# A change to a kernel

A Trainium2 kernel in raw Bass. Each change is traced through the code before it is run; then its result is given, and at the end why.

## The inputs

From the reference program:

~~~python
D_MODEL = 1024
BATCH = 1
SEQ = 512
DEPTH = 1
CTX_LEN = 256
GRID_W = 64
ROPE_BASE = 10000.0
NORM_EPS = 1e-6
DA_HEADS = 4
DA_QK_DIM = 64
DA_V_DIM = 2 * DA_QK_DIM
DA_WIDTH = DA_HEADS * DA_V_DIM
Q_BLOCK = 128
GLA_HEADS = 4
GLA_K_DIM = 64
GLA_V_DIM = 128
GLA_WIDTH = GLA_HEADS * GLA_V_DIM
GLA_GATE_RANK = 16
GLA_GATE_TAU = 16.0
GLA_CHUNK = 64
MIX_WIDTH = DA_WIDTH + GLA_WIDTH
IN_PROJ_SIZES = (DA_HEADS * 2 * DA_QK_DIM, DA_HEADS * 2 * DA_QK_DIM, DA_WIDTH,
                 GLA_HEADS * GLA_K_DIM, GLA_HEADS * GLA_K_DIM, GLA_WIDTH, GLA_WIDTH,
                 GLA_GATE_RANK, GLA_GATE_RANK)
IN_PROJ_DIM = sum(IN_PROJ_SIZES)
N_GROUPS = 4
EXPERTS_PER_GROUP = 8
N_EXPERTS = N_GROUPS * EXPERTS_PER_GROUP
TOP_K = 2
EXPERT_HIDDEN = 512
DISPATCH_BLOCK = 128
DEPTH_2 = 2
D_FF = 2816
FFN_RES_SCALE = 0.5
A_HEADS = 8
A_HEAD_DIM = 64
A_PATTERNS = ((128, 1), (512, 4), (2048, 16))
A_BLOCK = 128
B_HEADS = 4
B_HEAD_DIM = 128
B_CONV = 4
B_CHUNK = 64
C_GROUPS = 4
def setup_inputs(seed=0):
    out = dict(first_inputs(seed))
    for name, value in second_inputs(seed + 1).items():
        if name != "x":
            out[name + "_2"] = value
    return out
def setup_inputs(seed=0):
    import zlib
    import numpy as np
    out = dict(_drawn_inputs(seed))
    spreads = {}
    factors = {'norm_mix_g': 3.892,
     'da_lambda': 6.947,
     'da_subln_g': 36.155,
     'gla_gate_b': 3.247,
     'gla_norm_g': 8.0,
     'router_group_b': 44.168,
     'router_expert_b': 29.824,
     'odd_conv_b_2': 3.826,
     'odd_d_skip_2': 9.578,
     'norm_ffn_g': 8.0}
    for name, (base, spread) in spreads.items():
        noise = np.random.default_rng([zlib.crc32(name.encode()), seed]).standard_normal(out[name].shape)
        drawn = base * np.exp(spread * noise) if base else spread * noise
        out[name] = jnp.asarray(drawn.astype(out[name].dtype))
    for name, factor in factors.items():
        out[name] = (out[name] * factor).astype(out[name].dtype)
    return out
~~~

## The kernel

This version passes the check below. Parts that the changes do not touch are left out, as marked.

~~~python
from contextlib import ExitStack
import numpy as np
import concourse.bass as bass
from concourse import mybir
from concourse.alu_op_type import AluOpType as ALU
F32 = mybir.dt.float32
F32R = mybir.dt.float32r
I32 = mybir.dt.int32
U32 = mybir.dt.uint32
ACT = mybir.ActivationFunctionType
AX = mybir.AxisListType
P = 128
BANK = 512
EPS = 1e-6
D = 1024
KD = D // P
SEQ = 512
CTX = 256
NT = SEQ // P
NC = CTX // P
ALL = NT + NC
CHUNK = 64
NEG = -1e30
RES = 0.5
class Stage(ExitStack):
# ... lines 26 to 28 left out
    def sb(self, name, shape, dt=F32, side=None):
        return self.enter_context(self.nc.sbuf_tensor(f"{self.name}_{name}", shape, dt, side=side))
    def sem(self, name):
        sem = self.enter_context(self.nc.semaphore(f"{self.name}_{name}"))
        self.sems.append(sem.num)
        return sem
    def block(self):
        return self.enter_context(self.nc.Block())
    def __exit__(self, *error):
        done = super().__exit__(*error)
# ... lines 39 to 49 left out
    def link(ins):
        count[0] += 1
        ins.then_inc(sem, 1)
        eng.wait_ge(sem, count[0])
    return link
def constants():
    p = np.arange(P)[:, None]
    f = np.arange(P)[None, :]
    same = (p // CHUNK) == (f // CHUNK)
    parts = {
# ... lines 60 to 74 left out
    parts["half_incl"] = np.where(j <= i, 0.0, NEG)
    parts["half_strict"] = np.where(j < i, 0.0, NEG)
    parts["iota"] = np.broadcast_to(np.arange(64.0)[None, :], (P, 64))
# ... lines 78 to 83 left out
        blocks.append(np.where(times > 0, np.log(np.maximum(times, 1)), NEG))
    parts["windows"] = np.concatenate(blocks, axis=1)
    tok = np.arange(SEQ)
    pos = np.stack([tok // 64, tok % 64], axis=-1).astype(np.float32)
    inv = np.power(np.float32(10000.0), -np.arange(16, dtype=np.float32) / np.float32(16))
# ... lines 89 to 94 stand in the diff
        at[name] = (cols, a.shape[1])
        cols += a.shape[1]
        data.append(a)
    return np.concatenate(data, axis=1), at
CONST_DATA, CONST_AT = constants()
RESIDENT = min(CONST_AT[name][0] for name in ("windows", "rope"))
class Core:
    def __init__(self, nc, args, es):
# ... lines 103 to 105 left out
        self.gains = es.enter_context(nc.sbuf_tensor("norm_gain_cols", [P, 2 * 6 * KD], F32))
        self.rs = es.enter_context(nc.sbuf_tensor("x_inverse_rms", [P, NT], F32))
        self.ps = es.enter_context(nc.psum_tensor("psum_banks", [P, 8, BANK], F32))
# ... lines 109 to 112 left out
    def c(self, name):
        at, n = CONST_AT[name]
        assert at + n <= RESIDENT
        return self.table[:, at:at + n]
    def late_constant(self, stack, name):
        at, n = CONST_AT[name]
        to = stack.enter_context(self.nc.sbuf_tensor(f"const_{name}", [P, n], F32))
        return to[:], (to[:], self.a["const_table"][:, at:at + n])
    def norm_gain(self, layer, n):
        at = (layer * 6 + n) * KD
# ... lines 123 to 128 left out
        block = s.block()
        @block.sync
        def _(sp):
            for dst, src in loads:
                sp.dma_start(dst, src, allow_slow_non_contiguous=True).then_inc(loaded, 16)
            sp.wait_ge(loaded, 16 * len(loads))
MOD_COLS = 2 * D
MOD_BLOCKS = MOD_COLS // BANK
MOD_GROUPS = 6 * D // MOD_COLS
MOD_RING = 8
STRIP = 32
def entry(k, mod_rows, h):
    nc, a = k.nc, k.a
    with Stage(nc, "entry") as s:
        cond, act = s.sb("cond", [P, 2, KD]), s.sb("act", [P, 2, KD])
        bias = s.sb("bias", [P, MOD_GROUPS, BANK])
        first, rest = s.sb("first", [P, BANK]), s.sb("rest", [P, MOD_GROUPS - 1, BANK])
        cols = s.sb("cols", [P, MOD_BLOCKS, P])
# ... lines 147 to 156 left out
        turned, high_ok, whole_ok, low_ok = (s.sem(n) for n in ("turned", "high_ok", "whole_ok", "low_ok"))
        block = s.block()
        wv = a["w_ada"][0].rearrange("(p k) n -> p k n", k=KD)
        rows = [ctx[:, t, :] for t in range(NC)] + [k.x[:, t, :] for t in range(NT)]
# ... lines 161 to 167 left out
        def scale(r, i):
# ... lines 169 to 186 left out
        def _(pe):
# ... lines 188 to 201 left out
                last = nc.tensor.transpose(k.ps[:, 3, c * P:(c + 1) * P], first[:, c * P:(c + 1) * P], k.c("ident"))
            last.then_inc(cols_mm, 1)
            pe.wait_ge(xn_v, ALL // 2)
            pe.wait_ge(xn_s, ALL // 2)
# ... lines 206 to 209 left out
                    last = nc.tensor.transpose(k.ps[:, 4 + n % TURN_BANKS, t * P:(t + 1) * P], xn[:, at + t, i * P:(i + 1) * P], k.c("ident"))
# ... lines 211 to 213 left out
        def _(eng):
# ... lines 215 to 235 left out
            for n, (r, i, at, tiles) in enumerate(jobs):
                eng.wait_ge(turned, n + 1)
                to = h.high[:, i, at * P:(at + tiles) * P]
                nc.scalar.activation(to, k.ps[:, 4 + n % TURN_BANKS, 0:tiles * P], ACT.Identity, bias=shift(r, i),
                                     scale=scale(r, i)).then_inc(high_ok, 1)
# ... lines 241 to 282 left out
        block = s.block()
# ... lines 284 to 320 left out
def turn(k, name, jobs, tiles, ahead=()):
    nc = k.nc
    cols = tiles * P
    split = isinstance(jobs[0][1], Split)
    with Stage(nc, name) as s:
        turned, out_v, out_s = s.sem("turned"), s.sem("out_v"), s.sem("out_s")
# ... lines 327 to 329 left out
        block = s.block()
        @block.sync
        def _(sp):
            load_ahead(sp, ahead, ahead_in)
# ... lines 334 to 343 left out
                    last = nc.tensor.transpose(k.ps[:, i % 8, t * P:(t + 1) * P], src, k.c("ident"))
# ... lines 345 to 378 left out
CHUNK_COLS = 256
class Conv:
    def __init__(self, taps, bias, at, tiles, view=lambda x: x):
        self.taps, self.bias, self.at, self.tiles, self.view = taps, bias, at, tiles, view
# ... lines 383 to 386 left out
def first_chunk(raw, w_dram, first=0):
    return [(raw[:], w_dram.rearrange("(k p) n -> p k n", p=P)[:, :, first:first + CHUNK_COLS])]
def project(k, name, x, w_dram, parts, raw=None, k_tiles=KD, also=(), apart=0):
# ... lines 390 to 393 left out
    with Stage(nc, name) as s:
# ... lines 395 to 407 left out
        block = s.block()
# ... lines 409 to 468 left out
        def run(eng, odd, split, convolve):
            free = free_s if odd else free_v
            split(0, 0, None)
            for part in walk:
                U = len(part.units)
# ... lines 474 to 501 left out
        def _(eng):
# ... lines 503 to 507 left out
            def convolve(part, c, u):
# ... lines 509 to 515 left out
                nc.scalar.activation(part.dest(c, part.units[u]), part.conv.view(acc[:, u, :]), ACT.Silu,
                                     bias=part.conv.shift(tile)).then_inc(silu_ok, 1)
# ... lines 518 to 537 left out
def by_tokens(dst, at=0):
    return lambda c, unit: dst[:, unit[1], bass.ds(c * CHUNK_COLS + at, CHUNK_COLS)]
def token_units(tiles):
    return [("tokens", t) for t in range(tiles)]
def by_features(dst):
    per = CHUNK_COLS // P
# ... lines 544 to 546 left out
DA_H, DA_QK, DA_V = 4, 64, 128
GLA_H, GLA_K, GLA_V, RANK = 4, 64, 128, 16
GLA_QK = GLA_H * GLA_K
TAU = 16.0
KEYS = SEQ + CTX
N_CH = KEYS // CHUNK
CTX_CH = CTX // CHUNK
# ... lines 554 to 563 left out
        for half, (u, w) in enumerate(((x1, x2), (x2, x1))):
# ... lines 565 to 567 left out
        for half, op in enumerate((ALU.subtract, ALU.add)):
            ops.tensor_tensor(xv[:, :, :, half, :], scratch(a, half), scratch(b, half), op).then_inc(turned, 1)
def gates(k, h, w_in, w2, gate_b, g, rotated, table):
    nc = k.nc
    first = 3 * 512 + 2 * GLA_QK + 2 * 512
    with Stage(nc, "gates") as s:
# ... lines 574 to 581 left out
        tiles = list(enumerate(rotated))
        turns = [(s.sb(f"rope_a{n}", [P, 2, 512]), s.sb(f"rope_b{n}", [P, 2, 512]),
                  s.sem(f"rope_products{n}"), s.sem(f"rope_ok{n}")) for n in range(2)]
        block = s.block()
        @block.gpsimd
        def _(pool):
            rope(k, pool, nc.gpsimd, table, tiles[0:2], *turns[0])
        @block.sync
        def _(sp):
            sp.wait_ge(cleared, 2)
            sp.dma_start(raw[:, :, 0:2 * RANK],
                         w_in.rearrange("(k p) n -> p k n", p=P)[:, :, first:first + 2 * RANK]).then_inc(w_in_sem, 16)
            for d in range(2):
                cols = slice(d * GLA_QK, (d + 1) * GLA_QK)
                sp.dma_start(w2b[d * RANK:(d + 1) * RANK, cols], w2[d]).then_inc(w_in_sem, 16)
                sp.dma_start(w2b[2 * RANK:2 * RANK + 1, cols], gate_b[d:d + 1, :]).then_inc(w_in_sem, 16)
# ... lines 598 to 626 left out
        def _(eng):
            eng.wait_ge(w_in_sem, 80)
            nc.scalar.activation(w.high[:], raw[:], ACT.Copy).then_inc(w_high, 1)
            for t in range(ALL):
                eng.wait_ge(zmm, t + 1)
                nc.scalar.activation(g[:, t, :], k.ps[:, 2 + t, :], ACT.Copy).then_inc(zc, 1)
            eng.wait_ge(nab, ALL)
            nc.scalar.activation(na[:], na[:], ACT.Exp).then_inc(exped, 1)
            eng.wait_ge(exped, 1)
            nc.scalar.activation(na[:], na[:], ACT.Ln, bias=1.0).then_inc(lg, 1)
def gla_prepare(k, d, pair, g, qk_t, q_dec, k_inv, k_end_t, decay):
    nc = k.nc
    tri = k.c("tri_bwd" if d else "tri_fwd")
    end = 0 if d else CHUNK - 1
    with Stage(nc, f"gla_prep{d}{pair}") as s:
# ... lines 642 to 645 left out
        block = s.block()
# ... lines 647 to 649 left out
        def _(pe):
            for t in range(ALL):
                at = 0 if t < NC else 1
                col = (t - (NC if at else 0)) * P
# ... lines 654 to 658 left out
        def _(eng):
            eng.wait_ge(mm, 1)
            nc.scalar.activation(b[:, 0:CTX], k.ps[:, 0, 0:CTX], ACT.Copy, scale=1.0 / TAU).then_inc(bc, 1)
            nc.scalar.activation(b[:, CTX:KEYS], k.ps[:, 1, 0:SEQ], ACT.Copy, scale=1.0 / TAU).then_inc(bc, 1)
            eng.wait_ge(bc, 2)
            nc.scalar.activation(e_q[:], b[:, CTX:KEYS], ACT.Exp).then_inc(ee, 1)
            nc.scalar.activation(e_k[:], b[:, CTX:KEYS], ACT.Exp, scale=-1.0).then_inc(ee, 1)
            nc.scalar.activation(decay.unsqueeze(2), ends, ACT.Exp).then_inc(ee, 1)
            eng.wait_ge(dd, 1)
            nc.scalar.activation(diff[:], diff[:], ACT.Exp).then_inc(ee, 1)
        @block.vector
        def _(v):
# ... lines 671 to 676 left out
            nc.vector.tensor_tensor(k_inv, qk_t[:, 2 + pair, CTX:KEYS], e_k[:], ALU.mult).then_inc(out, 1)
            v.wait_ge(ee, 4)
            nc.vector.tensor_tensor(k_end_t, qk_t[:, 2 + pair, :], diff[:], ALU.mult).then_inc(out, 1)
def gla_states(k, d, k_end, vals, decay, states):
    nc = k.nc
    order = scan_order(d)
    with Stage(nc, f"gla_state{d}") as s:
        mm, chain = s.sem("mm"), s.sem("chain")
        cleared = s.sem("cleared")
        block = s.block()
        @block.tensor
        def _(pe):
            for n, c in enumerate(order[:-1]):
                t, half = divmod(c, 2)
# ... lines 691 to 701 left out
        def _(v):
            for pair in range(2):
                nc.vector.memset(states[pair][:, 0, :], 0.0).then_inc(chain, 1)
            for n, c in enumerate(order[:-1]):
                v.wait_ge(mm, n + 1)
                v.wait_ge(chain, 2 * n + 2)
                for pair in range(2):
                    nc.vector.scalar_tensor_tensor(out=states[pair][:, n + 1, :], in0=states[pair][:, n, :],
                                                   scalar=decay[pair][:, c:c + 1], in1=k.ps[:, n % 8, pair * P:(pair + 1) * P],
                                                   op0=ALU.mult, op1=ALU.add).then_inc(chain, 1)
def scan_order(d):
# ... lines 713 to 780 stand in the diff
    with Stage(nc, "diff_attn") as s:
        p = s.sb("p", [P, 2, 2, KEYS])
# ... lines 783 to 789 stand in the diff
        small, lam_ok, lam_exp = s.sem("small"), s.sem("lam_sums"), s.sem("lam_exp")
        score, biased, soft = s.sem("score"), s.sem("bias"), s.sem("soft")
        comb, turned, a_in, pv, outc = s.sem("combined"), s.sem("turned"), s.sem("a_t_in"), s.sem("pv"), s.sem("out")
        block = s.block()
        @block.gpsimd
        def _(pool):
            nc.gpsimd.memset(zeros[:], 0.0).then_inc(zeros_ok, 1)
        @block.sync
        def _(sp):
            groups = zeroed.rearrange("(g t p) d -> g p t d", p=P, t=3)
            sp.wait_ge(zeros_ok, 1)
# ... lines 801 to 861 stand in the diff
            for i in range(2):
                link(nc.vector.tensor_tensor(prod[:, i, :], lam_rows[:, 2 * i, :], lam_rows[:, 2 * i + 1, :], ALU.mult))
            for i in range(2):
                nc.vector.tensor_reduce(lam[:, i:i + 1], prod[:, i, :], AX.X, ALU.add).then_inc(lam_ok, 1)
            v.wait_ge(lam_exp, 1)
            link(nc.vector.tensor_tensor(lam[:, 0:1], lam[:, 3:4], lam[:, 2:3], ALU.subtract))
            link(nc.vector.tensor_scalar(lam[:, 0:1], lam[:, 0:1], lambda_init, None, ALU.subtract))
            def maxima(u):
# ... lines 870 to 893 stand in the diff
def norm_heads(k, name, x, groups, width, mult=None, eps=EPS):
    nc = k.nc
    with Stage(nc, name) as s:
        sq = s.sb("sq", [P, groups, width])
        ss, rs = s.sb("ss", [P, groups]), s.sb("rs", [P, groups])
        squared, chain, root = s.sem("squared"), s.sem("chain"), s.sem("root")
        block = s.block()
        @block.scalar
        def _(eng):
            nc.scalar.activation(sq[:], x, ACT.Square).then_inc(squared, 1)
            eng.wait_ge(chain, 2)
            nc.scalar.activation(rs[:], ss[:], ACT.Sqrt).then_inc(root, 1)
# ... lines 906 to 919 left out
        done = s.sem("done")
        block = s.block()
        @block.scalar
        def _(eng):
            for x in parts:
                nc.scalar.activation(x, x, ACT.Silu).then_inc(done, 1)
# ... lines 926 to 929 left out
        block = s.block()
        @block.vector
        def _(v):
            link = in_order(v, chain)
            factor = gain.unsqueeze(1).to_broadcast([P, NT, D])
            link(nc.vector.tensor_tensor(y, y, factor, ALU.mult))
            link(nc.vector.tensor_tensor(k.x[:], k.x[:], y, ALU.add))
def first_mixer(k, es, mod_rows):
    nc, a = k.nc, k.a
    w_in = a["w_in"][0]
    q_dec = [[None] * 2 for _ in range(2)]
    outer = es.enter_context(ExitStack())
    def sb(stack, name, shape):
        return stack.enter_context(nc.sbuf_tensor(name, shape, F32))
    with ExitStack() as st:
        h_t = split_sb(st, nc, "h_t", [P, KD, KEYS], side="right")
        entry(k, mod_rows, h_t)
        tok = sb(outer, "tok", [P, ALL, 5 * 512])
# ... lines 948 to 959 stand in the diff
    gla_v = tok[:, :, 3 * 512:4 * 512]
    with ExitStack() as st:
        q_t, k_t = sb(st, "q_t", [P, DA_H, SEQ]), sb(st, "k_t", [P, DA_H, KEYS])
# ... lines 963 to 969 stand in the diff
                       k.expert_rows)
    with ExitStack() as st:
        q_dec, k_inv, k_end, states, decay = ([], [], [], [], [])
        for d in range(2):
            q_dec.append([sb(st, f"q_dec{d}{i}", [P, SEQ]) for i in range(2)])
            k_inv.append([sb(st, f"k_inv{d}{i}", [P, SEQ]) for i in range(2)])
            states.append([sb(st, f"states{d}{i}", [P, N_CH, GLA_V]) for i in range(2)])
        for d in range(2):
            with ExitStack() as st2:
                k_end = [sb(st2, f"k_end{d}{i}", [P, ALL, P]) for i in range(2)]
                decay = [sb(st2, f"decay{d}{i}", [P, N_CH]) for i in range(2)]
                k_end_t = [sb(st2, f"k_end_t{d}{i}", [P, KEYS]) for i in range(2)]
                for i in range(2):
                    gla_prepare(k, d, i, g, qk_t, q_dec[d][i][:], k_inv[d][i][:], k_end_t[i][:], decay[i][:])
# ... lines 984 to 990 stand in the diff
               [(y[:, :, 512:1024], gate_r)])
    with ExitStack() as st:
        y_t = split_sb(st, nc, "mix_t", [P, KD, SEQ])
        raw = sb(st, "w_out_chunk", [P, KD, CHUNK_COLS])
        proj = tok[:, 0:NT, 0:D]
# ... lines 996 to 1010 left out
        done = s.sem("done")
        block = s.block()
        @block.vector
        def _(v):
            for scale, gain in pairs:
                nc.vector.scalar_tensor_tensor(out=scale, in0=scale, scalar=1.0, in1=gain, op0=ALU.add,
                                               op1=ALU.mult).then_inc(done, 1)
# ... lines 1018 to 1020 left out
        done = s.sem("done")
        block = s.block()
        @block.vector
        def _(v):
            nc.vector.tensor_scalar(x, x, factor, None, ALU.mult).then_inc(done, 1)
GROUPS, PER_GROUP = 4, 8
N_E = GROUPS * PER_GROUP
TOP = 2
HID = 512
ROWS = 64
# ... lines 1031 to 1033 left out
PIECES = 3
HT = HID // P
def narrow_projection(k, name, h, w_rows, bias, n, out):
    nc = k.nc
    with Stage(nc, name) as s:
# ... lines 1039 to 1041 left out
        mm, lt_ok, turned = s.sem("mm"), s.sem("biased"), s.sem("turned")
        block = s.block()
# ... lines 1044 to 1051 left out
                last = nc.tensor.transpose(k.ps[:, 1, t * n:(t + 1) * n], lt[:, t * P:(t + 1) * P], k.c("ident")[0:n, 0:n])
            last.then_inc(turned, 1)
        @block.scalar
        def _(eng):
            nc.scalar.activation(w.high[:], w_rows[:], ACT.Copy).then_inc(w_high, 1)
        @block.vector
        def _(v):
# ... lines 1059 to 1061 left out
            nc.vector.tensor_scalar(lt[:], k.ps[0:n, 0, :], bias, None, ALU.add).then_inc(lt_ok, 1)
            v.wait_ge(turned, 1)
            nc.vector.tensor_copy(out, k.ps[:, 1, 0:NT * n].rearrange("p (t n) -> p t n", t=NT))
def route(k, logits, weights, dest, block_e):
    nc = k.nc
    with Stage(nc, "route") as s:
# ... lines 1068 to 1076 left out
        both, pos = small("both", NT, N_E), small("pos", NT, N_E)
# ... lines 1078 to 1082 left out
        first = s.sb("first", [P, N_E])
# ... lines 1084 to 1089 left out
        block = s.block()
        @block.scalar
        def _(eng):
            eng.wait_ge(ready, 1)
            nc.scalar.activation(ge[:], ge[:], ACT.Exp).then_inc(exps, 1)
            eng.wait_ge(ready, 2)
            nc.scalar.activation(top[1][:], top[1][:], ACT.Exp).then_inc(exps, 1)
        @block.tensor
        def _(pe):
            pe.wait_ge(both_ok, 1)
            rhs = both[:].rearrange("p t e -> p (t e)")
            nc.tensor.matmul(k.ps[:, 0, 0:NT * N_E], k.c("before"), rhs, start=True, stop=True)
            nc.tensor.matmul(k.ps[:, 1, 0:NT * N_E], k.c("ones"), rhs, start=True, stop=True).then_inc(mm, 1)
# ... lines 1103 to 1175 left out
        block = s.block()
# ... lines 1177 to 1188 left out
        block = s.block()
        @block.gpsimd
        def _(pool):
            for n in range(NT * TOP):
                pool.indirect_dma_start(out=rows[:, n, :], out_offset=None, in_=table,
                                        in_offset=bass.IndirectOffsetOnAxis(ap=dest[:, n:n + 1], axis=0)).then_inc(loaded, 16)
            pool.wait_ge(loaded, 16 * NT * TOP)
# ... lines 1196 to 1198 left out
    w, rows = weights[n % PIECES], (KD, KD, HT)[n % PIECES]
# ... lines 1200 to 1203 left out
        block = s.block()
        @block.sync
        def _(sp):
            for n in range(2):
                piece_load(sp, ring, n, (0, 1), weights, k.experts_in)
def experts(k, name, start, units, block_e, table, ring, weights):
    nc = k.nc
    R = 4
# ... lines 1212 to 1217 left out
    with Stage(nc, name) as s:
# ... lines 1219 to 1226 left out
        block = s.block()
# ... lines 1228 to 1230 left out
        def _(sp):
# ... lines 1232 to 1238 left out
            with if_used(sp):
                load_x(0)
                load_x(1)
                for u in range(units):
                    pair = pair_of(u)
                    for part in range(PIECES):
# ... lines 1245 to 1247 left out
                        if n >= R:
                            used = (n - R) // PIECES + 1
# ... lines 1250 to 1272 left out
                    last = nc.tensor.transpose(k.ps[:, q // 4, (q % 4) * P:(q % 4 + 1) * P], x[:, u % 2, q::KD], k.c("ident"))
# ... lines 1274 to 1299 left out
                        last = nc.tensor.transpose(k.ps[:, 4, c * P:(c + 1) * P], hh[:, c::HT], k.c("ident"))
# ... lines 1301 to 1355 left out
        row0, both, scaled, added = s.sem("row0"), s.sem("both"), s.sem("gated"), s.sem("added")
        squares, mean, root, inverse, x_ok = (s.sem(n) for n in ("squares", "mean", "root", "inverse", "x_ok"))
        block = s.block()
# ... lines 1359 to 1409 left out
        block = s.block()
        @block.vector
        def _(v):
            link = in_order(v, chain)
            link(nc.vector.tensor_tensor(x, x, gain.unsqueeze(1).to_broadcast([P, NT, D]), ALU.mult))
            if shift is not None:
                link(nc.vector.tensor_tensor(x, x, shift.unsqueeze(1).to_broadcast([P, NT, D]), ALU.add))
def everywhere(row):
    return row.to_broadcast([P, row.shape[1]])
def first_experts(k, es, mod_rows):
    nc, a = k.nc, k.a
    table = k.expert_rows
    def sb(stack, name, shape, dt=F32):
        return stack.enter_context(nc.sbuf_tensor(name, shape, dt))
    outer = es.enter_context(ExitStack())
# ... lines 1425 to 1432 left out
        rows = sb(st, "mod_rows2", [P, 3, D])
# ... lines 1434 to 1457 left out
        rows = sb(st, "expert_rows_sb", [P, NT * TOP, D])
# ... lines 1459 to 1471 left out
        buf = s.sb("rows", [P, P])
        loaded, turned, done = s.sem("loaded"), s.sem("turned"), s.sem("done")
        block = s.block()
        @block.sync
        def _(sp):
            at = 0
            for src, dst in rows:
                sp.dma_start(buf[at:at + dst.shape[1], :], src).then_inc(loaded, 16)
                at += dst.shape[1]
        @block.tensor
        def _(pe):
            pe.wait_ge(loaded, 16 * len(rows))
            nc.tensor.transpose(k.ps[:, 0, 0:total], buf[0:total, :], k.c("ident")[0:total, 0:total]).then_inc(turned, 1)
        @block.vector
        def _(v):
            v.wait_ge(turned, 1)
            at = 0
            for _, dst in rows:
                nc.vector.tensor_copy(dst, k.ps[:, 0, at:at + dst.shape[1]]).then_inc(done, 1)
                at += dst.shape[1]
class Seam:
    def __init__(self, k, s, rows, ready, factor, gain, next_gain, u, junk, part, xn, stats):
        self.k, self.rows, self.ready, self.factor = k, rows, ready, factor
# ... lines 1495 to 1501 left out
        self.turned, self.high_ok, self.low_ok = s.sem("turned"), s.sem("high_ok"), s.sem("low_ok")
    def moment(self, x, t):
        at = (NT if x else 0) + t
        return self.stats[:, at:at + 1]
    def banks(self, t):
        return self.k.ps[:, 2 * t:2 * t + 2, :].rearrange("p b (i n) -> p (b i) n", n=P)
# ... lines 1508 to 1516 left out
                last = nc.tensor.transpose(self.banks(t)[:, i, :], self.xn[:, t % 2, i * P:(i + 1) * P], self.k.c("ident"))
# ... lines 1518 to 1652 left out
        block = s.block()
# ... lines 1654 to 1779 left out
        def _(pool):
            seam.pool(pool)
def features_to_tokens(k, name, sources, dst):
    n = len(sources)
    per = min(4, n)
# ... lines 1785 to 1790 left out
        scaled_v, scaled_s, turned = s.sem("scaled_v"), s.sem("scaled_s"), s.sem("turned")
        high_ok, low_ok = s.sem("high_ok"), s.sem("low_ok")
        ahead_in = s.sem("ahead_in")
        block = s.block()
        @block.sync
        def _(sp):
            load_ahead(sp, ahead, ahead_in)
# ... lines 1798 to 1802 left out
                    last = nc.tensor.transpose(k.ps[:, i, t * P:(t + 1) * P], xn[:, t, i * P:(i + 1) * P], k.c("ident"))
# ... lines 1804 to 1806 left out
        def _(eng):
            for t in range(1, NT, 2):
                nc.scalar.activation(xn[:, t, :], k.x[:, t, :], ACT.Copy, scale=k.rs[:, t:t + 1]).then_inc(scaled_s, 1)
            for i in range(KD):
                eng.wait_ge(turned, i + 1)
                nc.scalar.activation(u.high[:, i, :], k.ps[:, i, :], ACT.Copy, scale=gain[:, i:i + 1]).then_inc(high_ok, 1)
# ... lines 1813 to 1825 left out
        block = s.block()
        @block.sync
        def _(sp):
            load_ahead(sp, ahead, ahead_in)
        @block.tensor
        def _(pe):
            seam.tensor(pe)
        @block.scalar
        def _(eng):
            seam.scalar(eng)
        @block.vector
        def _(v):
            seam.vector(v)
        @block.gpsimd
        def _(pool):
            seam.pool(pool)
# ... lines 1842 to 1851 left out
def ffn(k, name, layer, which, raw, u, next_gain=None, ahead=((), ()), out=None):
    gain = k.a["norm_w_2"][layer][4 * which + 1:4 * which + 2]
    with ExitStack() as st:
        st.enter_context(k.nc.sbuf_tensor(f"{name}_before_hidden", [P, 40], F32))
# ... lines 1856 to 1861 left out
        negated, exped, logged, done = s.sem("negated"), s.sem("exped"), s.sem("logged"), s.sem("done")
        block = s.block()
        @block.vector
        def _(v):
            nc.vector.scalar_tensor_tensor(out=na[:], in0=x, scalar=-1.0, in1=x, op0=ALU.mult, op1=ALU.min).then_inc(negated, 1)
            v.wait_ge(logged, 1)
            nc.vector.scalar_tensor_tensor(out=out, in0=x, scalar=0.0, in1=na[:], op0=ALU.max, op1=ALU.add).then_inc(done, 1)
        @block.scalar
        def _(eng):
            eng.wait_ge(negated, 1)
            nc.scalar.activation(na[:], na[:], ACT.Exp).then_inc(exped, 1)
            eng.wait_ge(exped, 1)
            nc.scalar.activation(na[:], na[:], ACT.Ln, bias=1.0).then_inc(logged, 1)
# ... lines 1875 to 1878 left out
    scale = WIN_D ** -0.5
    pairs = WIN_H // 2
    units = [(pair, t) for pair in range(pairs) for t in range(NT - 1, -1, -1)]
    U = len(units)
    with Stage(nc, "windows") as s:
        sc, p, pt = s.sb("scores", [P, 3, 2, SEQ]), s.sb("p", [P, 2, 2, SEQ]), s.sb("p_t", [P, 2, 2, SEQ])
        heads = s.sb("heads", [P, NT, 2 * pairs * WIN_D])
        mx, den = s.sb("mx", [P, U, 2]), s.sb("den", [P, U, 2])
        score, masked, biased, soft = s.sem("score"), s.sem("masked"), s.sem("bias"), s.sem("soft")
        inverse, turned, pt_in = s.sem("inverse"), s.sem("turned"), s.sem("pt_in")
        pv, out_ok = s.sem("pv"), s.sem("out_ok")
        final, high_ok, low_ok = s.sem("final"), s.sem("high_ok"), s.sem("low_ok")
        block = s.block()
# ... lines 1892 to 1913 left out
                        last = nc.tensor.transpose(k.ps[:, 4 + hh, q * P:(q + 1) * P], p[:, u % 2, hh, q * P:(q + 1) * P], k.c("ident"))
# ... lines 1915 to 1938 left out
                    last = nc.tensor.transpose(k.ps[:, pair, t * P:(t + 1) * P], heads[:, t, pair * P:(pair + 1) * P], k.c("ident"))
# ... lines 1940 to 2015 left out
        lg, lnr, last = s.sb("log_gates", [P, 2, BLOCKS]), s.sb("lnr", [P, 2, BLOCKS]), s.sb("last", [P, BLOCKS])
        beta_log, g, cum, ebias, tmp = (s.sb(x, [P, BLOCKS]) for x in ("beta_log", "g", "cum", "ebias", "tmp"))
        w_high, w_low, mm, lt_ok, turned, squared, summed = (s.sem(x) for x in (
            "w_high", "w_low", "mm", "lt_ok", "turned", "squared", "summed"))
        picked, negated, exped, logged, chain, ss_ok, lnr_ok = (s.sem(x) for x in (
            "picked", "negated", "exped", "logged", "chain", "ss_ok", "lnr_ok"))
        alog_ok, g_ok, sums_mm, steps, outs, masked = (s.sem(x) for x in ("alog_ok", "g_ok", "sums_mm", "steps", "outs", "masked"))
        block = s.block()
# ... lines 2024 to 2128 left out
        def _(v):
            link = in_order(v, chain)
            v.wait_ge(mm, 1)
            link(nc.vector.tensor_copy(cum, k.ps[:, 0, 0:n]))
            link(nc.vector.tensor_copy(last, k.ps[:, 1, 0:n]))
            nc.vector.tensor_tensor(rest, last, cum, ALU.subtract).then_inc(sub, 1)
        @block.scalar
        def _(eng):
            eng.wait_ge(chain, 1)
            nc.scalar.activation(exps, cum, ACT.Exp).then_inc(done, 1)
            nc.scalar.activation(ends, k.ps[:, 2:4, 0:n], ACT.Exp).then_inc(done, 1)
            eng.wait_ge(sub, 1)
            nc.scalar.activation(rest, rest, ACT.Exp).then_inc(done, 1)
# ... lines 2142 to 2149 left out
        def own(hp):
            return slice(hp * CHUNK, (hp + 1) * CHUNK)
# ... lines 2152 to 2215 left out
        def _(pe):
            for n, (side, g) in enumerate(jobs):
                for b in range(4):
                    c, hh = divmod(g * 4 + b, 2)
                    last = nc.tensor.transpose(k.ps[:, n, b * P:(b + 1) * P], pair_columns(qkv, 2 + 2 * side + hh, c), k.c("ident"))
                last.then_inc(turned, 1)
# ... lines 2222 to 2251 left out
        def own(hp):
            return slice(hp * CHUNK, (hp + 1) * CHUNK)
# ... lines 2254 to 2322 left out
        def own(hp):
            return slice(hp * CHUNK, (hp + 1) * CHUNK)
# ... lines 2325 to 2340 left out
        def _(v):
            for g in range(4):
                v.wait_ge(u_mm, g + 1)
                nc.vector.tensor_copy(u[:, g * 4:(g + 1) * 4, :].rearrange("p b n -> p (b n)"), k.ps[:, g, :]).then_inc(u_ok, 1)
        @block.scalar
        def _(eng):
            for g in range(2):
                eng.wait_ge(w_mm, g + 1)
                for hp in range(2):
                    nc.scalar.activation(w_t[:, hp, g * 8:(g + 1) * 8, :].rearrange("p b n -> p (b n)"), k.ps[:, 4 + 2 * g + hp, :], ACT.Copy).then_inc(w_ok, 1)
# ... lines 2351 to 2359 left out
        def own(hp):
            return slice(hp * CHUNK, (hp + 1) * CHUNK)
# ... lines 2362 to 2406 left out
        def _(eng):
            nc.scalar.activation(z_t[:], z_t[:], ACT.Silu).then_inc(silu_ok, 1)
            for c in range(chunks):
                eng.wait_ge(o_mm, c + 1)
                nc.scalar.activation(out[:, 2 * c:2 * c + 2, :], pairs(2 + c % 2), ACT.Copy).then_inc(o_ok, 1)
# ... lines 2412 to 2422 left out
        def _(sp):
            load_ahead(sp, ahead, ahead_in)
        @block.tensor
        def _(pe):
            for n, (hh, part) in enumerate(jobs):
                for c in range(4):
                    last = nc.tensor.transpose(k.ps[:, n, c * P:(c + 1) * P], o[:, 2 * (part * 4 + c) + hh, :], k.c("ident"))
                last.then_inc(turned, 1)
# ... lines 2431 to 2446 left out
        def _(eng):
            for n in range(4):
                eng.wait_ge(gated, 2 * n + 2)
                nc.scalar.activation(part_of(mix.high, n), part_of(whole, n), ACT.Copy).then_inc(high_ok, 1)
# ... lines 2451 to 2455 left out
        def _(v):
            link = in_order(v, chain)
            for step in steps:
                link(step(k.nc.vector))
# ... lines 2460 to 2464 left out
        def _(eng):
            k.nc.scalar.activation(x, x, func).then_inc(done, 1)
# ... lines 2467 to 2472 left out
        def sb(stack, name, shape):
            return stack.enter_context(nc.sbuf_tensor(f"even_{name}", shape, F32))
# ... lines 2475 to 2681 left out
        def sb(stack, name, shape):
            return stack.enter_context(nc.sbuf_tensor(f"odd_{name}", shape, F32))
# ... lines 2684 to 2783 left out
~~~

## The check

Each version is built for the chip and then run in the instruction-level simulator with its race detector on. The run must end, and the outputs must be finite and agree with the reference within bounds. A version can fail by a data race, a semaphore race, a deadlock, NaN or inf, wrong values, a read of memory that it has not written, or a refusal by the build. The simulator fills memory that was never written with NaN and refuses most reads of bytes that still belong to an earlier tile. The race detector takes semaphore waits and drains, with what follows from them, as order. Queue order serves between TensorE's matmuls and transposes, except in the row-tile case below; on another engine it does not order a compute instruction's write after an earlier compute instruction's read, whatever the distance. It also counts as data races, when nothing orders them, two engines on one PSUM bank and 32-partition quadrant, reads included; two matmuls from different row tiles of one tiling mode into one bank and quadrant; and two Pool instructions in which different Q7 cores both read or both write the same 16 partitions, the cores being counted from each operand's start partition. A wait on an engine's compute instruction covers its earlier compute instructions. Most reads of SBUF or PSUM bytes last written under another tensor's name are refused, padding included.

## Change 1, to the kernel above

~~~diff
--- before.py
+++ after.py
@@ -89,6 +89,8 @@
     ang = (pos[:, :, None] * inv).astype(np.float32).reshape(SEQ, 32)
     rope = np.concatenate([np.cos(ang), np.sin(ang)], axis=1)
     parts["rope"] = rope.reshape(NT, P, 64).transpose(1, 0, 2).reshape(P, NT * 64)
+    parts["half_fwd"] = j <= i
+    parts["half_bwd"] = j >= i
     at, cols, data = {}, 0, []
     for name, a in parts.items():
         a = np.ascontiguousarray(a, dtype=np.float32)
@@ -713,68 +715,83 @@
     if d == 0:
         return list(range(N_CH))
     return list(range(CTX_CH))[::-1] + list(range(CTX_CH, N_CH))[::-1]
-def gla_output(k, q_dec, k_inv, vals, states, out):
+def gla_output(k, q_dec, k_inv, vals, states, out, masks):
     nc = k.nc
     orders = [scan_order(d) for d in range(2)]
     with Stage(nc, "gla_out") as s:
-        sc = s.sb("scores", [P, 2, GLA_H * P])
-        score, masked, used, done, copied = s.sem("score"), s.sem("masked"), s.sem("used"), s.sem("done"), s.sem("copied")
-        block = s.block()
-        units = [(t, d) for t in range(NT) for d in range(2)]
-        def region(first, h):
-            return k.ps[:, first + h % 2, (h // 2) * P:(h // 2 + 1) * P]
+        sc = s.sb("scores", [P, 2, 2, 2, 2, CHUNK])
+        score, masked, carried, used, copied = s.sem("score"), s.sem("masked"), s.sem("carried"), s.sem("used"), s.sem("copied")
+        block = s.block()
+        def own(half):
+            return slice(half * CHUNK, (half + 1) * CHUNK)
+        def score_bank(t, h, d):
+            at = (2 * d + h // 2) * CHUNK
+            return k.ps[:, 2 * (t % 2) + h % 2, at:at + CHUNK]
+        def out_bank(t, h):
+            return k.ps[:, 4 + 2 * (t % 2) + h % 2, (h // 2) * P:(h // 2 + 1) * P]
         @block.tensor
         def _(pe):
-            def scores(n):
-                t, d = units[n]
-                if n >= 2:
-                    pe.wait_ge(masked, n - 1)
-                for h in range(GLA_H):
-                    rows = slice((h % 2) * GLA_K, (h % 2 + 1) * GLA_K)
-                    last = nc.tensor.matmul(region(2 * (n % 2), h), k_inv[d][h // 2][rows, t * P:(t + 1) * P],
-                                            q_dec[d][h // 2][rows, t * P:(t + 1) * P], start=True, stop=True)
+            def scores(t):
+                if t >= 2:
+                    pe.wait_ge(masked, 2 * (t - 1))
+                for d in range(2):
+                    for pair in range(2):
+                        for half in range(2):
+                            cols = slice((2 * t + half) * CHUNK, (2 * t + half + 1) * CHUNK)
+                            for hp in range(2):
+                                last = nc.tensor.matmul(score_bank(t, 2 * pair + hp, d)[own(half), :], k_inv[d][pair][own(hp), cols],
+                                                        q_dec[d][pair][own(hp), cols], start=True, stop=True)
                 last.then_inc(score, 1)
+            def outputs(t):
+                if t >= 2:
+                    pe.wait_ge(copied, t - 1)
+                for d in range(2):
+                    for pair in range(2):
+                        for half in range(2):
+                            c = 2 * t + half
+                            for hp in range(2):
+                                last = nc.tensor.matmul(out_bank(t, 2 * pair + hp)[own(half), :],
+                                                        q_dec[d][pair][own(hp), c * CHUNK:(c + 1) * CHUNK],
+                                                        states[d][pair][own(hp), orders[d].index(CTX_CH + c), :],
+                                                        start=d == 0 and pair == 0, stop=False, skip_group_check=True)
+                last.then_inc(carried, 1)
+                pe.wait_ge(masked, 2 * t + 2)
+                pe.wait_ge(carried, t + 1)
+                for d in range(2):
+                    for pair in range(2):
+                        for hp in range(2):
+                            h = 2 * pair + hp
+                            for half in range(2):
+                                last = nc.tensor.matmul(out_bank(t, h)[own(half), :], sc[own(half), t % 2, d, hp, pair, :],
+                                                        vals[own(half), NC + t, h * P:(h + 1) * P],
+                                                        start=False, stop=d == 1, skip_group_check=True)
+                last.then_inc(used, 1)
             scores(0)
-            for n, (t, d) in enumerate(units):
-                if n + 1 < len(units):
-                    scores(n + 1)
-                pe.wait_ge(masked, n + 1)
-                if t >= 2 and d == 0:
-                    pe.wait_ge(copied, t - 1)
-                for h in range(GLA_H):
-                    rows = slice((h % 2) * GLA_K, (h % 2 + 1) * GLA_K)
-                    o = region(4 + 2 * (t % 2), h)
-                    at = (h % 2) * 2 * P + (h // 2) * P
-                    nc.tensor.matmul(o, sc[:, n % 2, at:at + P], vals[:, NC + t, h * P:(h + 1) * P],
-                                     start=d == 0 and h < 2, stop=False, skip_group_check=True)
-                    for half in range(2):
-                        c = 2 * t + half
-                        last = nc.tensor.matmul(o[half * CHUNK:(half + 1) * CHUNK, :],
-                                                q_dec[d][h // 2][rows, c * CHUNK:(c + 1) * CHUNK],
-                                                states[d][h // 2][rows, orders[d].index(CTX_CH + c), :],
-                                                start=False, stop=d == 1, skip_group_check=True)
-                last.then_inc(used, 1)
-        @block.vector
-        def _(v):
-            for n, (t, d) in enumerate(units):
-                v.wait_ge(score, n + 1)
-                if n >= 2:
-                    v.wait_ge(used, n - 1)
-                tri = k.c("tri_bwd" if d else "tri_fwd")
-                nc.vector.tensor_tensor(sc[:, n % 2, :].rearrange("p (b h n) -> p b h n", b=2, h=2),
-                                        k.ps[:, 2 * (n % 2):2 * (n % 2) + 2, 0:2 * P].rearrange("p b (h n) -> p b h n", h=2),
-                                        tri.unsqueeze(1).unsqueeze(1).to_broadcast([P, 2, 2, P]), ALU.mult).then_inc(masked, 1)
+            for t in range(NT):
+                if t + 1 < NT:
+                    scores(t + 1)
+                outputs(t)
+        @block.vector
+        def _(v):
+            for t in range(NT):
+                v.wait_ge(score, t + 1)
+                if t >= 2:
+                    v.wait_ge(used, t - 1)
+                first = 2 * (t % 2)
+                for d in range(2):
+                    nc.vector.tensor_tensor(sc[:, t % 2, d],
+                                            k.ps[:, first:first + 2, 2 * d * CHUNK:2 * (d + 1) * CHUNK].rearrange("p b (h n) -> p b h n", h=2),
+                                            masks[d].unsqueeze(1).unsqueeze(1).to_broadcast([P, 2, 2, CHUNK]), ALU.mult).then_inc(masked, 1)
         @block.scalar
         def _(eng):
             for t in range(NT):
-                eng.wait_ge(used, 2 * t + 2)
+                eng.wait_ge(used, t + 1)
                 first = 4 + 2 * (t % 2)
                 nc.scalar.activation(out(t).rearrange("p (h b n) -> p b h n", b=2, h=2),
                                      k.ps[:, first:first + 2, 0:2 * P].rearrange("p b (h n) -> p b h n", h=2),
                                      ACT.Copy).then_inc(copied, 1)
 def diff_attention(k, q_t, k_t, vals, lam_rows, lambda_init, out, zeroed):
     nc = k.nc
-    scale = DA_QK ** -0.5
     KT = KEYS // P
     units = [(h, t) for h in range(DA_H) for t in range(NT)]
     U = len(units)
@@ -783,7 +800,7 @@
         a = s.sb("a", [P, 2, KEYS])
         at_ = s.sb("a_t", [P, 2, KEYS])
         mx = s.sb("mx", [P, 2 * U])
-        den = s.sb("den", [P, 2 * U])
+        den, inv, ratio = s.sb("den", [P, 2 * U]), s.sb("inv", [P, 2 * U]), s.sb("ratio", [P, U])
         lam = s.sb("lam", [P, 4])
         prod = s.sb("prod", [P, 2, DA_QK])
         zeros, zeros_ok, zeros_out = s.sb("zeros", [P, 3, D]), s.sem("zeros_ok"), s.sem("zeros_out")
@@ -801,61 +818,69 @@
             for n in range(groups.shape[0]):
                 sp.dma_start(groups[n], zeros[:]).then_inc(zeros_out, 16)
             sp.wait_ge(zeros_out, 16 * groups.shape[0])
+        def banks(n):
+            first = 2 * (n % 3)
+            return k.ps[:, first:first + 2, :].rearrange("p b n -> p (b n)")[:, 0:KEYS]
+        def turned_banks():
+            return k.ps[:, 6:8, :].rearrange("p b n -> p (b n)")[:, 0:KEYS]
+        def out_bank(u):
+            at = KEYS - BANK + (u % 2) * P
+            return k.ps[:, 7, at:at + P]
         @block.tensor
         def _(pe):
             def scores(u):
                 h, t = units[u]
-                for m in range(2):
-                    n = 2 * u + m
-                    if n >= 2:
-                        pe.wait_ge(soft, n - 1)
-                    rows = slice(m * DA_QK, (m + 1) * DA_QK)
-                    for b, (at, w) in enumerate(((0, 512), (512, KEYS - 512))):
-                        last = nc.tensor.matmul(k.ps[:, 2 * m + b, 0:w], q_t[rows, h, t * P:(t + 1) * P],
+                if 2 * u + 2 > 3:
+                    pe.wait_ge(soft, 2 * u - 1)
+                for at, w in ((0, BANK), (BANK, KEYS - BANK)):
+                    for m in range(2):
+                        rows = slice(m * DA_QK, (m + 1) * DA_QK)
+                        last = nc.tensor.matmul(banks(2 * u + m)[:, at:at + w], q_t[rows, h, t * P:(t + 1) * P],
                                                 k_t[rows, h, at:at + w], start=True, stop=True)
-                    last.then_inc(score, 1)
+                        if at:
+                            last.then_inc(score, 1)
+            def values(u):
+                h = units[u][0]
+                pe.wait_ge(a_in, u + 1)
+                if u >= 1:
+                    pe.wait_ge(outc, u)
+                for q in range(KT):
+                    last = nc.tensor.matmul(out_bank(u), at_[:, u % 2, q * P:(q + 1) * P], vals[:, q, h * P:(h + 1) * P],
+                                            start=q == 0, stop=q == KT - 1)
+                last.then_inc(pv, 1)
             scores(0)
-            for u in range(U + 1):
+            for u in range(U):
                 if u + 1 < U:
                     scores(u + 1)
                 if u:
-                    w = u - 1
-                    h = units[w][0]
-                    pe.wait_ge(a_in, w + 1)
-                    if w >= 2:
-                        pe.wait_ge(outc, w - 1)
-                    for q in range(KT):
-                        last = nc.tensor.matmul(k.ps[:, 6 + w % 2, 0:P], at_[:, w % 2, q * P:(q + 1) * P],
-                                                vals[:, q, h * P:(h + 1) * P], start=q == 0, stop=q == KT - 1)
-                    last.then_inc(pv, 1)
-                if u < U:
-                    pe.wait_ge(comb, u + 1)
-                    for q in range(KT):
-                        b, col = divmod(q, 4)
-                        last = nc.tensor.transpose(k.ps[:, 4 + b, col * P:(col + 1) * P], a[:, u % 2, q * P:(q + 1) * P], k.c("ident"))
-                    last.then_inc(turned, 1)
-        def banks(m):
-            return k.ps[:, 2 * m:2 * m + 2, :].rearrange("p b n -> p (b n)")[:, 0:KEYS]
+                    values(u - 1)
+                pe.wait_ge(comb, u + 1)
+                for q in range(KT):
+                    if q == BANK // P and u:
+                        pe.wait_ge(outc, u)
+                    last = nc.tensor.transpose(turned_banks()[:, q * P:(q + 1) * P], a[:, u % 2, q * P:(q + 1) * P], k.c("ident"))
+                last.then_inc(turned, 1)
+            values(U - 1)
         @block.scalar
         def _(eng):
             eng.wait_ge(lam_ok, 2)
             nc.scalar.activation(lam[:, 2:4], lam[:, 0:2], ACT.Exp).then_inc(lam_exp, 1)
-            for u in range(U + 1):
-                if u < U:
-                    for m in range(2):
-                        n = 2 * u + m
-                        eng.wait_ge(biased, n + 1)
-                        if u >= 2:
-                            eng.wait_ge(comb, u - 1)
-                        nc.scalar.activation(p[:, u % 2, m, :], banks(m), ACT.Exp, bias=mx[:, n:n + 1], scale=scale,
-                                             accum_out=den[:, n:n + 1]).then_inc(soft, 1)
+            def copy(u):
+                eng.wait_ge(turned, u + 1)
+                if u >= 2:
+                    eng.wait_ge(pv, u - 1)
+                nc.scalar.activation(at_[:, u % 2, :], turned_banks(), ACT.Copy).then_inc(a_in, 1)
+            for u in range(U):
+                for m in range(2):
+                    n = 2 * u + m
+                    eng.wait_ge(biased, n + 1)
+                    if u >= 2:
+                        eng.wait_ge(comb, u - 1)
+                    nc.scalar.activation(p[:, u % 2, m, :], banks(n), ACT.Exp, bias=mx[:, n:n + 1],
+                                         accum_out=den[:, n:n + 1]).then_inc(soft, 1)
                 if u:
-                    w = u - 1
-                    eng.wait_ge(turned, w + 1)
-                    if w >= 2:
-                        eng.wait_ge(pv, w - 1)
-                    nc.scalar.activation(at_[:, w % 2, :], k.ps[:, 4:6, :].rearrange("p b n -> p (b n)")[:, 0:KEYS],
-                                         ACT.Copy).then_inc(a_in, 1)
+                    copy(u - 1)
+            copy(U - 1)
         @block.vector
         def _(v):
             link = in_order(v, small)
@@ -870,24 +895,23 @@
                 for m in range(2):
                     n = 2 * u + m
                     v.wait_ge(score, n + 1)
-                    link(nc.vector.tensor_reduce(mx[:, n:n + 1], banks(m), AX.X, ALU.max))
-                    nc.vector.tensor_scalar(mx[:, n:n + 1], mx[:, n:n + 1], -scale, None, ALU.mult).then_inc(biased, 1)
+                    nc.vector.tensor_reduce(mx[:, n:n + 1], banks(n), AX.X, ALU.max, negate=True).then_inc(biased, 1)
             def copy_out(u):
                 h, t = units[u]
                 v.wait_ge(pv, u + 1)
-                nc.vector.tensor_copy(out(t)[:, h * P:(h + 1) * P], k.ps[:, 6 + u % 2, 0:P]).then_inc(outc, 1)
+                nc.vector.tensor_scalar(out(t)[:, h * P:(h + 1) * P], out_bank(u), inv[:, 2 * u:2 * u + 1], None, ALU.mult).then_inc(outc, 1)
             maxima(0)
             for u in range(U):
                 if u + 1 < U:
                     maxima(u + 1)
                 v.wait_ge(soft, 2 * u + 2)
-                link(nc.vector.reciprocal(den[:, 2 * u:2 * u + 2], den[:, 2 * u:2 * u + 2]))
-                link(nc.vector.tensor_tensor(den[:, 2 * u + 1:2 * u + 2], den[:, 2 * u + 1:2 * u + 2], lam[:, 0:1], ALU.mult))
+                link(nc.vector.reciprocal(inv[:, 2 * u:2 * u + 2], den[:, 2 * u:2 * u + 2]))
+                link(nc.vector.scalar_tensor_tensor(out=ratio[:, u:u + 1], in0=den[:, 2 * u:2 * u + 1], scalar=inv[:, 2 * u + 1:2 * u + 2],
+                                                    in1=lam[:, 0:1], op0=ALU.mult, op1=ALU.mult))
                 if u >= 2:
                     v.wait_ge(turned, u - 1)
-                link(nc.vector.tensor_scalar(a[:, u % 2, :], p[:, u % 2, 0, :], den[:, 2 * u:2 * u + 1], None, ALU.mult))
-                nc.vector.scalar_tensor_tensor(out=a[:, u % 2, :], in0=p[:, u % 2, 1, :], scalar=den[:, 2 * u + 1:2 * u + 2],
-                                               in1=a[:, u % 2, :], op0=ALU.mult, op1=ALU.add).then_inc(comb, 1)
+                nc.vector.scalar_tensor_tensor(out=a[:, u % 2, :], in0=p[:, u % 2, 1, :], scalar=ratio[:, u:u + 1],
+                                               in1=p[:, u % 2, 0, :], op0=ALU.mult, op1=ALU.add).then_inc(comb, 1)
                 if u:
                     copy_out(u - 1)
             copy_out(U - 1)
@@ -948,12 +972,13 @@
         qk_t = sb(outer, "gla_qk_t", [P, 4, KEYS])
         g = sb(outer, "log_gates", [P, ALL, 2 * GLA_QK])
         rope_table, rope_load = k.late_constant(outer, "rope")
+        half_masks, mask_loads = zip(*(k.late_constant(outer, x) for x in ("half_fwd", "half_bwd")))
         project(k, "mix_in", h_t, w_in, [
             (0, 512, token_units(ALL)[NC:], by_tokens(tok)),
             (512, 2 * 512, token_units(ALL), by_tokens(tok, 512)),
             (3 * 512 + 2 * GLA_QK, 512, token_units(ALL), by_tokens(tok, 3 * 512)),
             (3 * 512, 2 * GLA_QK, feature_units([(0, 512), (512, 256)]), by_features(qk_t)),
-            (3 * 512 + 2 * GLA_QK + 512, 512, token_units(ALL)[NC:], by_tokens(tok, 4 * 512))], also=[rope_load], apart=96)
+            (3 * 512 + 2 * GLA_QK + 512, 512, token_units(ALL)[NC:], by_tokens(tok, 4 * 512))], also=[rope_load, *mask_loads], apart=96)
         gates(k, h_t, w_in, a["gla_gate_w2"][0], a["gla_gate_b"][0], g, [tok[:, NC + t, 0:1024] for t in range(NT)], rope_table)
     y = sb(outer, "mix", [P, NT, D])
     da_v = tok[:, :, 2 * 512:3 * 512]
@@ -963,7 +988,8 @@
         lam_rows = sb(st, "lam_rows", [P, 4, DA_QK])
         load_all(k, "lam_in", [(lam_rows[:], a["da_lambda"].to_broadcast([P, 4, DA_QK]))])
         turn(k, "turn_qk", [([tok[:, NC + t, i * P:(i + 1) * P] for t in range(NT)],
-                             q_t[:, i, :] if i < 4 else k_t[:, i - 4, CTX:KEYS], None, None) for i in range(8)], NT)
+                             q_t[:, i, :] if i < 4 else k_t[:, i - 4, CTX:KEYS], DA_QK ** -0.5 if i < 4 else None, None)
+                            for i in range(8)], NT)
         turn(k, "turn_kc", [([tok[:, t, (4 + i) * P:(5 + i) * P] for t in range(NC)],
                              k_t[:, i, 0:CTX], None, None) for i in range(4)], NC)
         diff_attention(k, q_t, k_t, da_v, lam_rows, 0.8 - 0.6, lambda t: y[:, t, 0:512],
@@ -984,7 +1010,7 @@
                 turn(k, f"turn_kend{d}", [([k_end_t[i][:, t * P:(t + 1) * P]], k_end[i][:, t, :], None, None)
                                           for i in range(2) for t in range(ALL)], 1)
                 gla_states(k, d, k_end, gla_v, decay, states[d])
-        gla_output(k, q_dec, k_inv, gla_v, states, lambda t: y[:, t, 512:1024])
+        gla_output(k, q_dec, k_inv, gla_v, states, lambda t: y[:, t, 512:1024], half_masks)
     gate_r = tok[:, NC:ALL, 4 * 512:5 * 512]
     silu_rows(k, "silu_r", [gate_r])
     norm_heads(k, "norm_mix_heads", y[:].rearrange("p t (h n) -> p (t h) n", n=P), NT * 8, P,
~~~

### Trace

1. Hunks in order.
- constants: adds `half_fwd`, `half_bwd` after `rope`.
- `gla_output`: `sc` is [P,2,2,2,2,64]; score banks 0-3, output banks 4-7; 64-row matmuls; new semaphore `carried`; new counts on `masked`, `used`.
- `diff_attention`: new `inv`, `ratio`; scores rotate over bank pairs 0-1, 2-3, 4-5; transposes go to banks 6-7; `out_bank` is bank 7, columns 256-511; waits on `soft` and `outc` change; the scale leaves Exp.
- `first_mixer`: masks loaded through `also`; `turn_qk` gets the factor 0.125; masks passed on.

2. Constants. `half_fwd` follows `rope`, so `RESIDENT` is unchanged and `late_constant` applies. The definitions of `i` and `j` are left out; `gla_output` needs [128, 64] with `i` the position within a chunk. In `sc` the partition is the key (lhsT is `k_inv`) and the column is the query. A forward scan keeps key <= query, that is partition <= column. `j <= i` gives that only if `j` runs along partitions, and the name `half_incl` does not settle it. The deciding lines are left out. The handling of `also` in `project` and of the factor in `turn` is left out as well.

3. `diff_attention`, score banks. `banks(n)` for n = 0..5 starts at banks 0, 2, 4, 0, 2, 4. `scores(u)` writes n = 2u and 2u+1, whose earlier users are 2u-3 and 2u-2. u=0: `2 > 3` is false, no wait. u=1: `soft >= 1`, covering Exp 0, and it writes n=2 (banks 4-5) and n=3 (banks 0-1). u=15: `soft >= 29` covers Exp 0..28, and n=31 reuses the banks of n=28. Each Exp follows `biased >= n+1`, so the VectorE max is covered too. Rows 0-63 (m=0) and rows 64-127 (m=1) are different row tiles, always in different banks. `score` is incremented on the two `at=512` matmuls; increment n+1 comes after both halves of score n in TensorE order. Closed by `pe.wait_ge(soft, 2 * u - 1)`.

4. Bank 7. It holds transposes q=4,5 (columns 0-255) and `out_bank` (256 + (u%2)·128, ending at 512). The accessors are the PE transposes, PE `values`, ScalarE `copy` and VectorE `copy_out`. The Trainium skill, "PSUM — Partial Sum Buffer", states that two engines on one bank and quadrant collide even on disjoint columns, so every pair is tested.
- `values(u)` against `copy(u)`: `pe.wait_ge(a_in, u + 1)`.
- `values(u)` against `copy_out(u-1)`: `pe.wait_ge(outc, u)`.
- `copy_out(u)` against `values(u)`: `pv >= u+1`; that also places it after `copy(u)` through `a_in`.
- Transposes q=4,5 of u against `copy_out(u-1)`: `if q == BANK // P and u: pe.wait_ge(outc, u)`.
- Transposes of u against `copy(u-1)`, banks 6 and 7: `values(u-1)` precedes them and waits `a_in >= u`.
- `copy(u)` against `copy_out(u-1)`: `turned >= u+1` comes from q=5, behind `outc >= u`.
- `copy_out(u)` against transposes q=0..3 of u+1: those are in bank 6 only.
`start=q == 0` clears bank 7's bits but keeps the data, and the group has no other matmul into bank 7 interleaved. `copy(u)` reads flat columns 0-767, all written by the six transposes.

5. Can the new order deadlock? PE: scores0, scores1, T0, scores2, values0, T1. ACT: Exp0-1, Exp2-3, copy0, Exp4-5, copy1. DVE: max(0), max(1), comb0, max(2), comb1, out0, max(3), comb2, out1.
scores1 needs soft 1, from Exp0. max(1) follows, then comb0 needs soft 2. T0 needs comb 1. scores2 needs soft 3: Exp2 needs `biased >= 3` only. copy0 needs turned 1. values0 needs a_in 1. max(2) needs score 6, and scores2 is already issued. comb1 needs soft 4. T1 needs comb 2, then at q=4 `outc >= 1`: out0 follows comb1 and needs pv 1, which is met. scores3 needs soft 5: Exp4 waits `biased >= 5`, `comb >= 1`, after copy0. Middle trip u=8: T8 waits `outc >= 8`, out7 follows comb8 and needs values7, issued before T8; max(9) before comb8 needs scores9, which needs Exp16, which follows copy6, needing T6 and pv 5. Last: copy15 needs turned 16 and pv 14, values15 needs a_in 16 and outc 15, out15 needs pv 16. No cycle appears.

6. SBUF hazards there. `p` slot rewrite: `comb >= u-1`. `a` slot: `turned >= u-1`. `at_` slot: `pv >= u-1`. `mx` is now written once and read behind `biased`. `inv` and `ratio` are written under `link`, so the next readers wait; `copy_out(u)` reads `inv[2u]`, linked a trip earlier. `den` is read after `soft >= 2u+2`. The `a` write has no earlier VectorE read of that slot.
Arithmetic: ratio = den0 · (1/den1) · lam; a = p1·ratio + p0; out = (a·V)/den0 = p0V/den0 + lam·p1V/den1, the old expression. Partitions of `out_bank` are query tokens, as are those of `inv`. Scaling q by 0.125 is exact, and the negated max becomes the bias at scale 1. Both denominators lie between 1 and 768, so the ratio is finite.

7. `gla_output` scores. Bank 2(t%2)+hp, columns (2d+pair)·64. Row tile `own(hp)` selects the bank, so two row tiles never share one. All are `start=True, stop=True`; the data of the neighbours survive. Columns 0-255 on both halves are written. t=2 waits `masked >= 2`, both reads of t=0; t=3 waits 4. VectorE reads columns 2d·64 onward as [b=hp, h=pair, 64], matching `sc[:, t%2, d]` and the later index `[d, hp, pair]`. VectorE reads banks 0-1 while PE writes 2-3. `sc` reuse waits `used >= t-1`. One PSUM input and one SBUF mask are legal.

8. `gla_output` outputs. First group: row tile hp, bank 4+2(t%2)+hp, partitions `own(half)`. `start` holds for d=0, pair=0 in each bank and half, clearing that half's two quadrants; pair 1 finds clear bits and overwrites; d=1 adds. Second group: row tile `own(half)`, output partitions `own(half)`. In one bank the two row tiles write quadrants 0-1 and 2-3, which are disjoint. Against the first group, row tile hp and row tile half meet in one quadrant: `last.then_inc(carried, 1)` with `pe.wait_ge(carried, t + 1)` orders them, the wait covering earlier matmuls. The next use of those banks, t+2, waits `copied >= t+1`, behind `used`. lhsT and rhs both start at `own(half)`. ScalarE waits `used >= t+1`, one increment per t, last value 4. `masked >= 2t+2` reaches 8 at t=3. Order: scores0, scores1, outputs0, scores2 (masked 2), outputs1 (masked 4); VectorE t=2 needs used 1. No cycle.

9. Space: two masks of 256 bytes each at 64 columns, plus 192 bytes for `inv` and `ratio`; `sc` stays 4 KiB.

10. Weighing. No fault is shown by the printed lines. The riskiest new access is bank 7 shared by three engines, closed by the `outc >= u` wait at q=4 and by `a_in >= u+1`; next is the row-tile change in `outputs`, closed by `carried`. The open point is the mask orientation of step 2, which would give wrong values if reversed. The version is expected to pass.

Verdict before the run: it passes the check (chance of passing: 72 in 100).

### Result

The version passed the check. It also gave the right result on a Trainium2 chip.

## Why change 1 passed

A near version failed with a data race:

~~~text
PsumBankConflict: PSUM bank conflict (core 0): PE WRITE(psum_banks) and the earlier PE WRITE(psum_banks) both use PSUM bank 4, partitions 64-95, and nothing orders them: the earlier instruction is PE instruction #2097 and engine PE is only synchronized with PE instructions through #2082. PSUM collision: two Tensor Engine matmuls from different row tiles (stationary operands at SBUF partitions 0 and 64, tiling mode 64x64) write the same PSUM bank quadrant (partitions 64-127 and 64-127) without ordering. The PE array runs different row tiles of one tiling mode concurrently; on trn2 this is NRT error 1004 (PSUM_COLLISION) at 4 or more fp32 columns per matmul and silently wrong sums at 1-2 colum [cut]
~~~

From that version to this one:

~~~diff
--- before.py
+++ after.py
@@ -720,65 +720,71 @@
     orders = [scan_order(d) for d in range(2)]
     with Stage(nc, "gla_out") as s:
-        sc = s.sb("scores", [P, 2, 2, 2, CHUNK])
-        score, masked, used, copied = s.sem("score"), s.sem("masked"), s.sem("used"), s.sem("copied")
-        block = s.block()
-        units = [(t, d) for t in range(NT) for d in range(2)]
+        sc = s.sb("scores", [P, 2, 2, 2, 2, CHUNK])
+        score, masked, carried, used, copied = s.sem("score"), s.sem("masked"), s.sem("carried"), s.sem("used"), s.sem("copied")
+        block = s.block()
         def own(half):
             return slice(half * CHUNK, (half + 1) * CHUNK)
-        def score_bank(n, h):
-            return k.ps[:, 2 * (n % 2) + h % 2, (h // 2) * CHUNK:(h // 2 + 1) * CHUNK]
+        def score_bank(t, h, d):
+            at = (2 * d + h // 2) * CHUNK
+            return k.ps[:, 2 * (t % 2) + h % 2, at:at + CHUNK]
         def out_bank(t, h):
             return k.ps[:, 4 + 2 * (t % 2) + h % 2, (h // 2) * P:(h // 2 + 1) * P]
         @block.tensor
         def _(pe):
-            def scores(n):
-                t, d = units[n]
-                if n >= 2:
-                    pe.wait_ge(masked, n - 1)
-                for pair in range(2):
-                    for half in range(2):
-                        cols = slice((2 * t + half) * CHUNK, (2 * t + half + 1) * CHUNK)
+            def scores(t):
+                if t >= 2:
+                    pe.wait_ge(masked, 2 * (t - 1))
+                for d in range(2):
+                    for pair in range(2):
+                        for half in range(2):
+                            cols = slice((2 * t + half) * CHUNK, (2 * t + half + 1) * CHUNK)
+                            for hp in range(2):
+                                last = nc.tensor.matmul(score_bank(t, 2 * pair + hp, d)[own(half), :], k_inv[d][pair][own(hp), cols],
+                                                        q_dec[d][pair][own(hp), cols], start=True, stop=True)
+                last.then_inc(score, 1)
+            def outputs(t):
+                if t >= 2:
+                    pe.wait_ge(copied, t - 1)
+                for d in range(2):
+                    for pair in range(2):
+                        for half in range(2):
+                            c = 2 * t + half
+                            for hp in range(2):
+                                last = nc.tensor.matmul(out_bank(t, 2 * pair + hp)[own(half), :],
+                                                        q_dec[d][pair][own(hp), c * CHUNK:(c + 1) * CHUNK],
+                                                        states[d][pair][own(hp), orders[d].index(CTX_CH + c), :],
+                                                        start=d == 0 and pair == 0, stop=False, skip_group_check=True)
+                last.then_inc(carried, 1)
+                pe.wait_ge(masked, 2 * t + 2)
+                pe.wait_ge(carried, t + 1)
+                for d in range(2):
+                    for pair in range(2):
                         for hp in range(2):
-                            last = nc.tensor.matmul(score_bank(n, 2 * pair + hp)[own(half), :], k_inv[d][pair][own(hp), cols],
-                                                    q_dec[d][pair][own(hp), cols], start=True, stop=True)
-                last.then_inc(score, 1)
-            def outputs(n):
-                t, d = units[n]
-                if t >= 2 and d == 0:
-                    pe.wait_ge(copied, t - 1)
-                for pair in range(2):
-                    for half in range(2):
-                        c = 2 * t + half
-                        for hp in range(2):
-                            nc.tensor.matmul(out_bank(t, 2 * pair + hp)[own(half), :], q_dec[d][pair][own(hp), c * CHUNK:(c + 1) * CHUNK],
-                                             states[d][pair][own(hp), orders[d].index(CTX_CH + c), :],
-                                             start=d == 0 and pair == 0, stop=False, skip_group_check=True)
-                pe.wait_ge(masked, n + 1)
-                for pair in range(2):
-                    for hp in range(2):
-                        h = 2 * pair + hp
-                        for half in range(2):
-                            last = nc.tensor.matmul(out_bank(t, h)[own(half), :], sc[own(half), n % 2, hp, pair, :],
-                                                    vals[own(half), NC + t, h * P:(h + 1) * P],
-                                                    start=False, stop=d == 1, skip_group_check=True)
+                            h = 2 * pair + hp
+                            for half in range(2):
+                                last = nc.tensor.matmul(out_bank(t, h)[own(half), :], sc[own(half), t % 2, d, hp, pair, :],
+                                                        vals[own(half), NC + t, h * P:(h + 1) * P],
+                                                        start=False, stop=d == 1, skip_group_check=True)
                 last.then_inc(used, 1)
             scores(0)
-            for n in range(len(units)):
-                if n + 1 < len(units):
-                    scores(n + 1)
-                outputs(n)
-        @block.vector
-        def _(v):
-            for n, (t, d) in enumerate(units):
-                v.wait_ge(score, n + 1)
-                if n >= 2:
-                    v.wait_ge(used, n - 1)
-                first = 2 * (n % 2)
-                nc.vector.tensor_tensor(sc[:, n % 2], k.ps[:, first:first + 2, 0:2 * CHUNK].rearrange("p b (h n) -> p b h n", h=2),
-                                        masks[d].unsqueeze(1).unsqueeze(1).to_broadcast([P, 2, 2, CHUNK]), ALU.mult).then_inc(masked, 1)
+            for t in range(NT):
+                if t + 1 < NT:
+                    scores(t + 1)
+                outputs(t)
+        @block.vector
+        def _(v):
+            for t in range(NT):
+                v.wait_ge(score, t + 1)
+                if t >= 2:
+                    v.wait_ge(used, t - 1)
+                first = 2 * (t % 2)
+                for d in range(2):
+                    nc.vector.tensor_tensor(sc[:, t % 2, d],
+                                            k.ps[:, first:first + 2, 2 * d * CHUNK:2 * (d + 1) * CHUNK].rearrange("p b (h n) -> p b h n", h=2),
+                                            masks[d].unsqueeze(1).unsqueeze(1).to_broadcast([P, 2, 2, CHUNK]), ALU.mult).then_inc(masked, 1)
         @block.scalar
         def _(eng):
             for t in range(NT):
-                eng.wait_ge(used, 2 * t + 2)
+                eng.wait_ge(used, t + 1)
                 first = 4 + 2 * (t % 2)
                 nc.scalar.activation(out(t).rearrange("p (h b n) -> p b h n", b=2, h=2),
~~~

The weakest place is `outputs` in `gla_output`, where two row tiles write one bank and quadrant. The state matmuls have their stationary operand at `own(hp)`, the score matmuls at `own(half)`, and both write `out_bank(...)[own(half), :]`. In bank 4 (hp=0, half=1), partitions 64-127 are written from row tile 0, then from row tile 64.

The rule comes from the message, and the Trainium skill, "PSUM — Partial Sum Buffer", agrees: writes from different row tiles of one tiling mode into one bank and quadrant need a wait or an explicit drain, since queue order does not serve.

The near version had only `pe.wait_ge(masked, n + 1)` between the groups, which orders TensorE only up to the end of `scores(n)`. If #2082 is the last matmul of `scores(0)`, eight matmuls of `scores(1)` follow and #2097 is the seventh state matmul (pair 1, half 1, hp 0: bank 4, partitions 64-127). The later write is likely the score matmul at hp=0, half=1.

This version adds `last.then_inc(carried, 1)` and `pe.wait_ge(carried, t + 1)`. It also issues both directions' state matmuls first, so the reverse hand-over comes only at t+2, behind `pe.wait_ge(copied, t - 1)`. The near version on a chip: not run.

The trace in hindsight. One sentence of step 3 is false as written: the row tiles m=0 and m=1 are in different banks only within one `scores(u)`. `banks(n)` rotates by three, so banks 0-1 are written from rows 0-63 at n=0 and from rows 64-127 at n=3; `pe.wait_ge(soft, 2 * u - 1)` orders that change of row tile. Step 8 decided it: it saw row tile hp and row tile half meet in one quadrant and closed that with `carried`, the wait the near version lacks. Step 10 ranked this place second, behind bank 7 of `diff_attention`; the waits listed in step 4 for that bank hold against the code. Step 2 rested on left-out lines (`i`, `j`, the handling of `also` and of the factor in `turn`), and step 9 took the masks' 64 columns from their use. The right values in the simulator and on the chip settle the mask orientation, the mask loads and the 0.125 factor.

To carry over. When a change cuts matmuls into 64-row tiles that accumulate into one PSUM region, list for each bank and quadrant the start partition of every writer's stationary operand. Wherever it changes, check for a TensorE wait that covers the earlier matmul's completion, directly or through another engine, or for an explicit drain.
